# A change to a kernel

A Trainium2 kernel in Tile. Each change is traced through the code before it is run; then its result is given, and at the end why.

## The inputs

From the reference program:

~~~python
D_MODEL = 1024
BATCH = 1
SEQ = 256
DEPTH = 2
MIX_WIDTH = D_MODEL
N_HEADS = 8
QK_NOPE_DIM = 64
QK_ROPE_DIM = 32
V_HEAD_DIM = 64
Q_LORA_RANK = 384
KV_LORA_RANK = 256
ATTN_WIDTH = N_HEADS * V_HEAD_DIM
ROPE_THETA = 10000.0
Q_BLOCK = 128
CONV_WIDTH = MIX_WIDTH - ATTN_WIDTH
CONV_GROUPS = 8
CONV_K = 3
PROJ_SPLITS = (Q_LORA_RANK, KV_LORA_RANK, QK_ROPE_DIM, CONV_WIDTH, CONV_WIDTH, CONV_WIDTH)
PROJ_WIDTH = sum(PROJ_SPLITS)
D_FF = 2816
FFN_RESIDUAL = 0.5
N_MOD = 9
EPS = 1e-6
kernel_name = "hybrid_mla_shortconv_macaron_adaln"
_drawn_inputs = setup_inputs
def setup_inputs(seed: int = 0) -> dict:
    key = jax.random.key(seed)
    ks = iter(jax.random.split(key, 32))
    L, D = DEPTH, D_MODEL
    def nrm(shape, scale):
        return jax.random.normal(next(ks), shape, jnp.float32) * scale
    def gain(shape):
        return 1.0 + nrm(shape, 0.05)
    x = nrm((BATCH, SEQ, D), 1.0)
    c = nrm((BATCH, D), 1.0)
    offset = jax.random.randint(next(ks), (BATCH, 1), 0, 4096, dtype=jnp.int32)
    positions = offset + jnp.arange(SEQ, dtype=jnp.int32)[None, :]
    return {
        "x": x, "c": c, "positions": positions,
        "w_ada": nrm((L, D, N_MOD * D), 0.3 * D ** -0.5),
        "b_ada": nrm((L, N_MOD * D), 0.01),
        "ffn1_norm": gain((L, D)),
        "ffn1_w_gu": nrm((L, D, 2 * D_FF), D ** -0.5),
        "ffn1_w_down": nrm((L, D_FF, D), D_FF ** -0.5),
        "mix_norm": gain((L, D)),
        "w_in": nrm((L, D, PROJ_WIDTH), D ** -0.5),
        "q_a_norm": gain((L, Q_LORA_RANK)),
        "w_uq": nrm((L, Q_LORA_RANK, N_HEADS * (QK_NOPE_DIM + QK_ROPE_DIM)), Q_LORA_RANK ** -0.5),
        "kv_a_norm": gain((L, KV_LORA_RANK)),
        "w_ukv": nrm((L, KV_LORA_RANK, N_HEADS * (QK_NOPE_DIM + V_HEAD_DIM)), KV_LORA_RANK ** -0.5),
        "conv_w": nrm((L, CONV_K, CONV_WIDTH), CONV_K ** -0.5),
        "attn_out_norm": gain((L, ATTN_WIDTH)),
        "conv_out_norm": gain((L, CONV_WIDTH)),
        "w_o": nrm((L, MIX_WIDTH, D), MIX_WIDTH ** -0.5),
        "ffn2_norm": gain((L, D)),
        "ffn2_w_gu": nrm((L, D, 2 * D_FF), D ** -0.5),
        "ffn2_w_down": nrm((L, D_FF, D), D_FF ** -0.5),
        "final_norm": gain((D,)),
    }
def setup_inputs(seed=0):
    import zlib
    import numpy as np
    out = dict(_drawn_inputs(seed))
    spreads = {}
    factors = {'q_a_norm': 2.984, 'ffn2_norm': 2.702}
    for name, (base, spread) in spreads.items():
        noise = np.random.default_rng([zlib.crc32(name.encode()), seed]).standard_normal(out[name].shape)
        drawn = base * np.exp(spread * noise) if base else spread * noise
        out[name] = __import__('jax').numpy.asarray(drawn.astype(out[name].dtype))
    for name, factor in factors.items():
        out[name] = (out[name] * factor).astype(out[name].dtype)
    return out
~~~

## The kernel

This version passes the check below. Parts that the changes do not touch are left out, as marked.

~~~python
import math
from contextlib import ExitStack
from fractions import Fraction
import numpy as np
import concourse.bass as bass
import concourse.tile as tile
from concourse import mybir
from concourse._compat import with_exitstack
F32 = mybir.dt.float32
F32R = mybir.dt.float32r
I32 = mybir.dt.int32
AF = mybir.ActivationFunctionType
ALU = mybir.AluOpType
AX = mybir.AxisListType
P = 128
L = 2
D = 1024
S = 256
KD = D // P
FF = 2816
NJ = FF // P
H = 8
QR = 384
KVR = 256
AW = 512
CW = 512
EPS = 1e-6
CH = 16 * P
NA = 72
SCALE = 96.0 ** -0.5
# ... lines 31 to 36 left out
C_MASK = 0
C_ID = 384
C_W = 512
O_FREQ = L * SM_L + 8
O_SGN = O_FREQ + 1
O_HPI = O_FREQ + 2
O_EPS = O_FREQ + 3
SM_W = O_FREQ + 4
# ... lines 45 to 72 left out
def _const_cols():
# ... lines 74 to 78 left out
    c[:, 3] = EPS
    return c
@with_exitstack
def trunk(ctx: ExitStack, tc, x_d, c_d, pos_d, small_d, cst_d, ada_d, gu1_d, dn1_d, win_d, up_d, wo_d, gu2_d, dn2_d, out_d):
    nc = tc.nc
    one = ctx.enter_context(tc.tile_pool(name="one", bufs=1))
    wp = ctx.enter_context(tc.tile_pool(name="wp", bufs=3))
# ... lines 86 to 92 stand in the diff
        return f"{s}_{uid[0]}"
    def f32(ap):
        return ap.bitcast(F32)
    def ps_tile():
        return psp.tile([P, 2, 512], F32, tag="ps", name=nm("ps"))
    def work(shape, tag, bufs=2, dt=F32):
        return wk.tile(shape, dt, tag=tag, name=nm(tag), bufs=bufs)
    x = one.tile([P, KD, S], F32, name="x")
    cb = one.tile([P, D], F32, name="cb")
    small = one.tile([P, SM_W], F32, name="small")
    cst = one.tile([P, C_W], F32, name="cst")
    uH = one.tile([P, KD, S + 2], F32R, name="uH")
    uL = one.tile([P, KD, S], F32R, name="uL")
    ones = one.tile([P, P], F32, name="ones")
    tq = one.tile([P, S], F32, name="tq")
    tk = one.tile([P, S], F32, name="tk")
    pi = one.tile([P, 32], I32, name="pi")
    nc.sync.dma_start(pi, pos_d)
# ... lines 111 to 117 stand in the diff
        return small[:, l * SM_L + off:l * SM_L + off + n]
    O_N = {0: NA, 1: NA + 8, 2: NA + 16}
    O_QN, O_KVN, O_CW, O_AN, O_CN = NA + 24, NA + 27, NA + 29, NA + 41, NA + 45
    mods = [one.tile([P, NA], F32, name=f"mod{l}") for l in range(L)]
    order = [(l, t) for l in range(L) for t in ADA_ORDER]
    ada_pos = [0]
    ada_tiles = []
    def ada_load(upto):
        while len(ada_tiles) < min(upto, len(order) // 2):
            c = len(ada_tiles)
            a = wk.tile([P, 2, D], F32, tag="ada", name=nm("ada"), bufs=2)
            nc.sync.dma_start(a.rearrange("p a b -> p (a b)"), ada_d[order[2 * c][0], c % (NA // 2)])
            ada_tiles.append(a)
    def ada(n):
        for _ in range(n):
            i = ada_pos[0]
            if i >= len(order):
                break
            ada_pos[0] += 1
            l, t = order[i]
            ada_load(i // 2 + 1)
            a = ada_tiles[i // 2][:, i % 2, :]
            nc.vector.tensor_tensor_reduce(out=a, in0=a, in1=cb, scale=1.0, scalar=sm(l, t),
                                           op0=ALU.mult, op1=ALU.add, accum_out=mods[l][:, t:t + 1])
        ada_load(ada_pos[0] // 2 + 1)
    stream = []
# ... lines 144 to 152 stand in the diff
    raws = []
    parts = []
    done = set()
    taken = [0]
    def fetch(upto):
        while len(raws) < min(upto, len(stream)):
            raw = wp.tile([P, CH], F32, tag="raw", name=nm("raw"), bufs=3)
            nc.sync.dma_start(raw[:, :stream[len(raws)][1]], stream[len(raws)][0])
            raws.append(raw)
    def split_next(limit):
        i = len(parts)
        if i >= min(limit, len(stream)) or (i >= 3 and i - 3 not in done):
            return None
        fetch(i + 1)
        n, cuts = stream[i][1], stream[i][2]
        hi = wp.tile([P, CH], F32R, tag="hi", name=nm("hi"), bufs=3)
        lo = wp.tile([P, CH], F32R, tag="lo", name=nm("lo"), bufs=3)
        raw = raws[i]
        parts.append((hi, lo))
        c = n // cuts
        zs = [slice(q * c, (q + 1) * c) for q in range(cuts)]
        def sub(z):
            nc.vector.tensor_tensor(lo[:, z], raw[:, z], f32(hi[:, z]), ALU.subtract)
        def hi_():
# ... lines 177 to 196 stand in the diff
        wh = hi[:, t * P:(t + 1) * P]
        wl = lo[:, t * P:(t + 1) * P]
        nc.tensor.matmul(dst[:, :n], wh, aH[:, :n], start=first, stop=False, skip_group_check=True)
        nc.tensor.matmul(dst[:, :S], wh, aL, start=False, stop=False, skip_group_check=True)
        nc.tensor.matmul(dst[:, :n], wl, aH[:, :n], start=False, stop=last, skip_group_check=True)
    class Stat:
# ... lines 203 to 239 stand in the diff
            self.l, self.sub = l, sub
            self.gs = work([P, 8], "gs", 2)
            self.stat = Stat(D)
        def shift(self, k, n=1):
            return mods[self.l][:, 3 * self.sub * 8 + k:3 * self.sub * 8 + k + n]
        def scales(self, k, n):
            m0 = (3 * self.sub + 1) * 8 + k
            nc.vector.scalar_tensor_tensor(self.gs[:, k:k + n], mods[self.l][:, m0:m0 + n], 1.0,
                                           sm(self.l, O_N[self.sub] + k, n), ALU.add, ALU.mult)
        def prepare(self):
            self.scales(0, KD)
            hcol = uH[:, :, S:S + 1].squeeze(2)
# ... lines 252 to 274 stand in the diff
            b = work([P, 2], "gb", 2)
            nc.vector.tensor_reduce(b, pg[:, :, S:S + 2], AX.X, ALU.add)
            g2 = work([P, 2, S], "g2", 2)
# ... lines 278 to 302 stand in the diff
            ro = rope()
            run(ro[:12])
# ... lines 305 to 348 stand in the diff
                z = slice((j % 2) * S, (j % 2 + 1) * S)
                todo.append((j, pts[j // 2][:, 0, z], pts[j // 2][:, 1, z], None))
# ... lines 351 to 358 stand in the diff
                    mm3(pt[:, h, :], w, 2 * k + h, uH[:, k, :], uL[:, k, :], k == 0, k == KD - 1, 0 if first else 2)
            while len(todo) > 1:
                evac(todo.pop(0), 0, None)
            n = ada0 + n_gu * (j - j0 + 1) // (NJ - j0) - ada_pos[0]
            sp = split_next(taken[0] + 2)
# ... lines 364 to 485 stand in the diff
            for k in range(2):
                vs = slice(1024 + k * 512, 1024 + (k + 1) * 512)
                nc.tensor.matmul(pv[:, tb, :], ckvH[:, k, z], wu[0][:, vs], start=(k == 0), stop=False)
# ... lines 489 to 622 stand in the diff
            ops.append(lambda: f(*a))
        ts = nc.vector.tensor_scalar
        stt = nc.vector.scalar_tensor_tensor
        def w(tag, bufs):
            return one.tile([P, 32], F32, name=nm("ro"))
        ang = w("cc", 3)
# ... lines 629 to 638 left out
        for i, e in enumerate((20, 9)):
# ... lines 640 to 642 left out
            cp = _parts(c, (9, 20))
            rnd(k, n, float(np.float32(float(c / TWO_PI))))
            dst = tot if i == 0 else r
# ... lines 646 to 662 left out
        sc = drp.tile([3, P, 32], F32, name="sc")
# ... lines 664 to 666 left out
        def spread():
# ... lines 668 to 671 left out
            for q, t in enumerate((1, 2, 1, 2, 0, 0, 0, 0)):
                nc.gpsimd.dma_start(tk[16 * q:16 * q + 16, :], v[t])
        ops.append(spread)
        return ops
    fin = Stat(D)
    pre = Pre(0, 0)
# ... lines 678 to 693 stand in the diff
        nc.sync.dma_start(out_d[:, m, :], y)
def _tiles(w):
    k, m = w.shape[-2:]
    w = w.reshape(w.shape[:-2] + (k // P, P, m // P, P))
    return np.swapaxes(w, -3, -2)
# ... lines 699 to 705 stand in the diff
        for name in ("b_ada", "ffn1_norm", "mix_norm", "ffn2_norm", "q_a_norm", "kv_a_norm"):
            cols.append(a[name][l].reshape(-1, P).T)
        for j in range(3):
            cols.append(a["conv_w"][l, j].reshape(-1, P).T)
        for name in ("attn_out_norm", "conv_out_norm"):
            cols.append(a[name][l].reshape(-1, P).T)
# ... lines 712 to 727 left out
    kv, kpe, q = w[:, :, QR:QR + KVR], w[:, :, QR + KVR:QR + KVR + 32], w[:, :, :QR]
# ... lines 729 to 735 left out
    t = t.transpose(0, 2, 1, 3, 4).reshape(L, 9, 16, P, P)
    g["win"] = np.ascontiguousarray(t.transpose(0, 1, 3, 2, 4).reshape(L, 9, P, CH))
    uk = a["w_ukv"].reshape(L, 2, P, H, 128)
    nope = uk[..., :64].reshape(L, 2, P, 4, P).transpose(0, 2, 3, 1, 4).reshape(L, P, 1024)
    v = uk[..., 64:].reshape(L, 2, P, 512).transpose(0, 2, 1, 3).reshape(L, P, 1024)
    uq = a["w_uq"].reshape(L, 3, P, H, 96)
# ... lines 742 to 748 stand in the diff
_INS = ("x", "c", "pos", "small", "cst", "ada", "gu1", "dn1", "win", "up", "wo", "gu2", "dn2")
def kernel(**inputs):
    import concourse.bacc as bacc
    from concourse.bass_utils import run_bass_kernel_spmd
    g = _layout({k: np.asarray(v) for k, v in inputs.items()})
    nc = bacc.Bacc("TRN2", target_bir_lowering=False, num_devices=1)
    arrays, args = {}, []
    for name in _INS:
        arrays[f"in_{name}"] = g[name]
        args.append(nc.dram_tensor(f"in_{name}", g[name].shape, mybir.dt.from_np(g[name].dtype), kind="ExternalInput").ap())
# ... lines 759 to 764 left out
~~~

## The check

Each version is built for the chip and then run in the instruction-level simulator with its race detector on. The run must end, and the outputs must be finite and agree with the reference within bounds. A version can fail by a data race, a semaphore race, a deadlock, NaN or inf, wrong values, a read of memory that it has not written, or a refusal by the build. The simulator fills memory that was never written with NaN and refuses most reads of bytes that still belong to an earlier tile. Tile gives a tile its slot at its first write; tiles of one tag take their slots in the order in which the code first writes them, while other ready work may be reordered; a deadlock over slots is found when the kernel is built. The race detector takes semaphore waits and drains, with what follows from them, as order. Queue order serves between TensorE's matmuls and transposes, except in the row-tile case below; on another engine it does not order a compute instruction's write after an earlier compute instruction's read, whatever the distance. It also counts as data races, when nothing orders them, two engines on one PSUM bank and 32-partition quadrant, reads included; two matmuls from different row tiles of one tiling mode into one bank and quadrant; and two Pool instructions in which different Q7 cores both read or both write the same 16 partitions, the cores being counted from each operand's start partition. A wait on an engine's compute instruction covers its earlier compute instructions. Most reads of SBUF or PSUM bytes last written under another tensor's name are refused, padding included.

## Change 1, to the kernel above

~~~diff
--- before.py
+++ after.py
@@ -86,7 +86,7 @@
     wk = ctx.enter_context(tc.tile_pool(name="wk", bufs=2))
     drp = ctx.enter_context(tc.tile_pool(name="drp", bufs=1, space=bass.MemoryType.DRAM))
     psp = ctx.enter_context(tc.tile_pool(name="psp", bufs=4, space=bass.MemoryType.PSUM))
-    ctx.enter_context(tc.manual_schedule(engines={mybir.EngineType.PE, mybir.EngineType.SP, mybir.EngineType.Pool, mybir.EngineType.DVE, mybir.EngineType.Activation}))
+    ctx.enter_context(tc.manual_schedule())
     uid = [0]
     def nm(s):
         uid[0] += 1
@@ -111,7 +111,8 @@
     nc.sync.dma_start(small, small_d)
     nc.sync.dma_start(x[:, 0:4, :], x_d[:, 0:4, :])
     nc.sync.dma_start(x[:, 4:8, :], x_d[:, 4:8, :])
-    nc.sync.dma_start(cb, c_d.partition_broadcast(P))
+    c1 = one.tile([1, D], F32, tag="aH", name="c1")
+    nc.sync.dma_start(c1, c_d)
     nc.gpsimd.memset(ones, 1.0)
     nc.gpsimd.memset(tq[0:64, :], 1.0)
     def sm(l, off, n=1):
@@ -144,9 +145,9 @@
     for l in range(L):
         stream += [(gu1_d[l, j], CH, 2) for j in range(NJ)]
         stream += [(dn1_d[l, j], CH, 2) for j in range(11)]
-        up = [(up_d[l, :, CH + 768 * q:CH + 768 * (q + 1)], 768, 1) for q in range(4)]
+        up = [(up_d[l, :, a:a + n], n, 2) for a, n in ((0, CH), (CH, 1536), (CH + 1536, 768), (CH + 2304, 768))]
         wi = [(win_d[l, j], CH, 2) for j in range(9)]
-        stream += wi[0:4] + [(up_d[l, :, 0:CH], CH, 2)] + up[0:1] + wi[4:6] + up[1:2] + wi[6:9] + up[2:4]
+        stream += wi[0:3] + up[0:2] + wi[3:4] + up[2:3] + wi[4:5] + up[3:4] + wi[5:9]
         stream += [(wo_d[l, j], CH, 2) for j in range(4)]
         stream += [(gu2_d[l, j], CH, 2) for j in range(NJ)]
         stream += [(dn2_d[l, j], CH, 2) for j in range(11)]
@@ -177,20 +178,27 @@
             for z in zs:
                 nc.scalar.activation(hi[:, z], raw[:, z], AF.Copy)
         return [hi_] + [lambda z=z: sub(z) for z in zs]
-    def chunk(ahead=2):
+    def chunk():
         i = taken[0]
         taken[0] += 1
-        while True:
-            t = split_next(i + 1 + ahead)
-            if t is None:
-                break
-            for f in t:
-                f()
         assert len(parts) > i
         fetch(min(i + 4, len(parts) + 3))
         return parts[i]
-    def finish(i=None):
-        done.add(taken[0] - 1 if i is None else i)
+    def finish():
+        done.add(taken[0] - 1)
+    jobs = []
+    def run(fs):
+        for f in fs or []:
+            f()
+    def job(*stages):
+        jobs.append(list(stages))
+    def step(*more):
+        live = jobs + [list(m) for m in more if m]
+        jobs.clear()
+        while live:
+            for j in live:
+                j.pop(0)()
+            live = [j for j in live if j]
     def mm3(dst, w, t, aH, aL, first, last, ext=0):
         hi, lo = w
         n = S + ext
@@ -203,37 +211,40 @@
         def __init__(self, n):
             self.acc = None
             self.n = n
-        def add(self, src):
+            self.sq = []
+        def square(self, src):
+            t = work([P, S], "sq" if self.acc else "acc", 3)
+            nc.scalar.activation(t, src, AF.Square)
             if self.acc is None:
-                self.acc = work([P, S], "acc", 2)
-                nc.scalar.activation(self.acc, src, AF.Square)
+                self.acc = t
             else:
-                sq = work([P, S], "sq", 2)
-                nc.scalar.activation(sq, src, AF.Square)
-                nc.vector.tensor_tensor(self.acc, self.acc, sq, ALU.add)
-        def rstd(self, tag, bufs=1, fill=None):
+                self.sq.append(t)
+        def add(self):
+            for t in self.sq:
+                nc.vector.tensor_tensor(self.acc, self.acc, t, ALU.add)
+            self.sq = []
+        def rstd(self, r):
             ps = ps_tile()[:, 0, :S]
             nc.tensor.matmul(ps, ones, self.acc, start=True, stop=True)
             y = work([P, S], "rs_y", 1)
-            nc.scalar.activation(y, ps, AF.Abs_reciprocal_sqrt, scale=1.0 / self.n, bias=small[:, O_EPS:O_EPS + 1])
             me = work([P, S], "rs_me", 1)
-            nc.vector.tensor_scalar(me, ps, 1.0 / self.n, EPS, ALU.mult, ALU.add)
-            if fill is not None:
-                fill()
             a = work([P, S], "rs_a", 1)
-            nc.vector.scalar_tensor_tensor(a, y, -0.5, y, ALU.mult, ALU.mult)
-            nc.vector.tensor_tensor(a, a, me, ALU.mult)
-            r = work([P, S], tag, bufs)
-            nc.vector.scalar_tensor_tensor(r, a, 1.5, y, ALU.add, ALU.mult)
-            return r
+            def guess():
+                nc.scalar.activation(y, ps, AF.Abs_reciprocal_sqrt, scale=1.0 / self.n, bias=small[:, O_EPS:O_EPS + 1])
+                nc.vector.tensor_scalar(me, ps, 1.0 / self.n, EPS, ALU.mult, ALU.add)
+            def newton():
+                nc.vector.scalar_tensor_tensor(a, y, -0.5, y, ALU.mult, ALU.mult)
+                nc.vector.tensor_tensor(a, a, me, ALU.mult)
+                nc.vector.scalar_tensor_tensor(r, a, 1.5, y, ALU.add, ALU.mult)
+            return [guess, newton]
     def warm(src, func):
         nc.scalar.activation(work([P, 1], "warm", 2), src, func)
-    def split(dH, dL, src, scale=None):
+    def hi_of(dH, src, scale=1.0):
+        nc.scalar.activation(dH, src, AF.Copy, scale=scale)
+    def lo_of(dL, dH, src, scale=None):
         if scale is None:
-            nc.scalar.activation(dH, src, AF.Copy)
             nc.vector.tensor_tensor(dL, src, f32(dH), ALU.subtract)
         else:
-            nc.scalar.activation(dH, src, AF.Copy, scale=scale)
             nc.vector.scalar_tensor_tensor(dL, src, scale, f32(dH), ALU.mult, ALU.subtract)
     class Pre:
         def __init__(self, l, sub):
@@ -252,23 +263,28 @@
             lcol = uH[:, :, S + 1:S + 2].squeeze(2)
             nc.scalar.activation(hcol, self.shift(0, KD), AF.Copy)
             nc.vector.tensor_tensor(lcol, self.shift(0, KD), f32(hcol), ALU.subtract)
-        def tile(self, k):
-            split(uH[:, k, :S], uL[:, k, :], x[:, k, :], self.gs[:, k:k + 1])
-            self.stat.add(x[:, k, :])
+        def stages(self, ks):
+            def hi():
+                for k in ks:
+                    hi_of(uH[:, k, :S], x[:, k, :], self.gs[:, k:k + 1])
+                for k in ks:
+                    self.stat.square(x[:, k, :])
+            def lo():
+                for k in ks:
+                    lo_of(uL[:, k, :], uH[:, k, :S], x[:, k, :], self.gs[:, k:k + 1])
+                self.stat.add()
+            return [hi, lo]
     def gate(l, sub, f):
         g = work([P, 8], "gate", 2)
         m0 = (3 * sub + 2) * 8
         nc.vector.tensor_scalar(g, mods[l][:, m0:m0 + 8], 1.0, f, ALU.add, ALU.mult)
         return g
+    def residual(src, m, g):
+        nc.vector.scalar_tensor_tensor(x[:, m, :], src, g[:, m:m + 1], x[:, m, :], ALU.mult, ALU.add)
     def ffn(l, sub, pre, nxt, n_gu, n_dn, first=False):
-        if True:
-            ffn_body(l, sub, pre, nxt, n_gu, n_dn, first)
-    def run(fs):
-        for f in fs or []:
-            f()
-    def ffn_body(l, sub, pre, nxt, n_gu, n_dn, first):
+        step()
         def start(j, pg, pu, r):
-            sg = work([P, S], "sg", 2)
+            sg = work([P, S], "cc", 3)
             if first:
                 nc.scalar.activation(sg, pg, AF.Silu)
                 return lambda: nc.vector.tensor_tensor(sg, pu, sg, ALU.mult), sg
@@ -278,25 +294,20 @@
             nc.vector.tensor_tensor(g2, pg[:, :, :S], r.unsqueeze(1).to_broadcast([P, 2, S]), ALU.mult)
             nc.scalar.activation(sg, g2[:, 0, :], AF.Silu, bias=b[:, 0:1])
             return (lambda: nc.vector.scalar_tensor_tensor(sg, g2[:, 1, :], b[:, 1:2], sg, ALU.add, ALU.mult)), sg
-        def hi_act(j, sg):
-            nc.scalar.activation(aH[:, j, :], sg, AF.Copy)
-        def lo_act(j, sg):
-            nc.vector.tensor_tensor(aL[:, j, :], sg, f32(aH[:, j, :]), ALU.subtract)
         def evac(e, n_ada, sp):
-            sp = sp or [None, None, None]
-            if sp[0]:
-                sp[0]()
+            sp = sp or [lambda: None] * 3
+            sp[0]()
             if e is None:
                 ada(n_ada)
-                run([f for f in sp[1:] if f])
+                run(sp[1:])
                 return
             mul, sg = start(*e)
             ada(n_ada)
-            run(sp[1:2] if sp[1] else [])
+            sp[1]()
             mul()
-            hi_act(e[0], sg)
-            run(sp[2:3] if sp[2] else [])
-            lo_act(e[0], sg)
+            hi_of(aH[:, e[0], :], sg)
+            sp[2]()
+            lo_of(aL[:, e[0], :], aH[:, e[0], :], sg)
         j0 = 0
         todo = []
         if first:
@@ -305,44 +316,50 @@
             ro = ro[12:]
             xr = one.tile([P, NJ, S], F32, tag="aL", name=nm("xr"))
             for k in range(KD):
-                pre.stat.add(x[:, k, :])
-            nc.scalar.activation(cb, cb, AF.Silu)
+                pre.stat.square(x[:, k, :])
+                pre.stat.add()
+            cp = ps_tile()
+            for q in range(2):
+                nc.tensor.matmul(cp[:, q, :], ones[0:1, :], c1[:, q * 512:(q + 1) * 512], start=True, stop=True)
+            nc.scalar.activation(cb, cp.rearrange("p a b -> p (a b)"), AF.Silu)
             ada_load(1)
             fetch(1)
-            r = pre.stat.rstd("r", fill=lambda: ada(1))
+            r = work([P, S], "r", 1)
+            guess, newton = pre.stat.rstd(r)
+            guess()
+            ada(1)
+            newton()
+            ada(1)
             pts = [ps_tile() for _ in range(4)]
-            ada(1)
             for k in range(KD):
+                ada_load(k + 2)
+                fetch(k + 2)
                 nc.vector.tensor_tensor(xr[:, k, :], x[:, k, :], r, ALU.mult)
                 pre.scales(k, 1)
-                hf = work([P, S], "sg", 2)
+                hf = work([P, S], "cc", 3)
                 nc.vector.tensor_scalar(hf, xr[:, k, :], pre.gs[:, k:k + 1], pre.shift(k), ALU.mult, ALU.add)
-                nc.scalar.activation(uH[:, k, :S], hf, AF.Copy)
+                hi_of(uH[:, k, :S], hf)
                 sp = split_next(k + 1)
                 sp[0]()
-                if k + 1 < KD:
-                    ada_load(k + 2)
-                    fetch(k + 2)
-                    ada(1)
-                nc.vector.tensor_tensor(uL[:, k, :], hf, f32(uH[:, k, :S]), ALU.subtract)
-                run(sp[1:2])
-                if k + 1 < KD:
-                    ada(1)
-                run(sp[2:])
+                sp[1]()
+                lo_of(uL[:, k, :], uH[:, k, :S], hf)
+                sp[2]()
                 run(ro[:5])
                 ro = ro[5:]
-                w = chunk(0)
+                if k + 1 < KD:
+                    ada(2)
+                w = chunk()
                 for j in range(8):
                     for h in range(2):
                         mm3(pts[j // 2][:, h, (j % 2) * S:(j % 2 + 1) * S], w, 2 * j + h, uH[:, k, :], uL[:, k, :],
                             k == 0 and j % 2 == 0, k == KD - 1)
                 finish()
             nc.sync.dma_start(cst, cst_d)
+            run(ro)
             j0 = 8
         aH = one.tile([P, NJ, S], F32R, tag="aH", name=nm("aH"))
         aL = one.tile([P, NJ, S], F32R, tag="aL", name=nm("aL"))
         if first:
-            run(ro)
             run(split_next(taken[0] + 1))
             run(split_next(taken[0] + 2))
             for j in range(8):
@@ -351,8 +368,7 @@
         r = None
         ada0 = ada_pos[0]
         for j in range(j0, NJ):
-            w = chunk(0)
-            fetch(taken[0] + 3)
+            w = chunk()
             pt = ps_tile()
             for k in range(KD):
                 for h in range(2):
@@ -364,122 +380,130 @@
             evac(todo.pop(0) if todo else None, n, sp)
             finish()
             if r is None and not first:
-                r = pre.stat.rstd("r")
+                r = work([P, S], "r", 1)
+                run(pre.stat.rstd(r))
             todo.append((j, pt[:, 0, :S], pt[:, 1, :S], None) if first else (j, pt, None, r))
         ada0 = ada_pos[0]
-        for m in range(KD):
-            ps = ps_tile()[:, 0, :S]
-            for k in range(NJ):
-                t = m * NJ + k
-                if t % 16 == 0:
-                    w = chunk(0)
-                    fetch(taken[0] + 3)
-                    n = max(0, ada0 + n_dn * min(t // 16 + 1, 9) // 9 - ada_pos[0])
-                    if todo:
-                        evac(todo.pop(0), n, split_next(taken[0] + 2))
-                        warm(small[:, O_EPS:O_EPS + 1], AF.Abs_reciprocal_sqrt)
-                    else:
-                        run(split_next(taken[0] + 2))
-                        ada(n)
-                    if t == 0:
-                        g = gate(l, sub, 0.5)
-                        if nxt is not None:
-                            nxt.prepare()
-                mm3(ps, w, t % 16, aH[:, k, :], aL[:, k, :], k == 0, k == NJ - 1)
-                if t % 16 == 15:
-                    finish()
-            nc.vector.scalar_tensor_tensor(x[:, m, :], ps, g[:, m:m + 1], x[:, m, :], ALU.mult, ALU.add)
-            if nxt is not None:
-                nxt.tile(m)
-            else:
-                fin.add(x[:, m, :])
+        for t in range(KD * NJ):
+            m, k = divmod(t, NJ)
+            if t % 16 == 0:
+                w = chunk()
+                n = max(0, ada0 + n_dn * min(t // 16 + 1, 9) // 9 - ada_pos[0])
+                sp = split_next(taken[0] + 2) or [lambda: None] * 3
+                if t == 0:
+                    evac(todo.pop(0), n, sp)
+                    warm(small[:, O_EPS:O_EPS + 1], AF.Abs_reciprocal_sqrt)
+                    g = gate(l, sub, 0.5)
+                    if nxt is not None:
+                        nxt.prepare()
+                else:
+                    step([sp[0], sp[1]], [lambda: ada(n)])
+            elif t % 16 == 8:
+                step([sp[2]] if t > 16 else None)
+            if k == 0:
+                ps = ps_tile()[:, 0, :S]
+            mm3(ps, w, t % 16, aH[:, k, :], aL[:, k, :], k == 0, k == NJ - 1)
+            if t % 16 == 15:
+                finish()
+            if k == NJ - 1:
+                tail = nxt.stages([m]) if nxt is not None else [lambda m=m: fin.square(x[:, m, :]), fin.add]
+                job(lambda ps=ps, m=m: residual(ps, m, g), *tail)
+        step()
     def mixer(l, pre, nxt):
         mf = one.tile([P, NJ, S], F32, tag="aH", name=nm("mf"))
         mr = one.tile([P, NJ, S], F32R, tag="aL", name=nm("mr"))
-        ckv, cq, kp, conv, V, K = mf[:, 0:2], mf[:, 2:5], mf[:, 0], mf[:, 5:9], mf[:, 9:13], mf[:, 13:21]
+        ckv, cq, conv, V, K = mf[:, 0:2], mf[:, 2:5], mf[:, 5:9], mf[:, 9:13], mf[:, 13:21]
         attn = mf[:, 0:4]
         ckvH, ckvL, cqH, cqL = mr[:, 0:2], mr[:, 2:4], mr[:, 4:7], mr[:, 7:10]
         atH, atL, cvH, cvL = mr[:, 0:4], mr[:, 10:14], mr[:, 14:18], mr[:, 18:22]
         Vv = V.rearrange("p a b -> p (a b)")
         ident = cst[:, C_ID:C_ID + P]
-        st = {"r": None, "n": 0}
-        def proj2():
-            w = chunk()
-            pt = ps_tile()
-            for i in range(2):
-                for k in range(KD):
-                    mm3(pt[:, i, :], w, i * KD + k, uH[:, k, :], uL[:, k, :], k == 0, k == KD - 1, 2)
-            finish()
-            if st["r"] is None:
-                st["r"] = pre.stat.rstd("r")
+        mask = cst[:, C_MASK:C_MASK + 384]
+        skv, sq_, scv, sat = Stat(KVR), Stat(QR), Stat(CW), Stat(AW)
+        r = work([P, S], "r", 1)
+        def ahead():
+            return split_next(taken[0] + 2)
+        def proj(pt, w, i):
+            for k in range(KD):
+                mm3(pt[:, i, :], w, i * KD + k, uH[:, k, :], uL[:, k, :], k == 0, k == KD - 1, 2)
+        def scaled(pt):
             b = work([P, 2], "pb", 4)
-            nc.vector.tensor_reduce(b, pt[:, :, S:S + 2], AX.X, ALU.add)
             g2 = work([P, 2, S], "g2", 2)
-            nc.vector.tensor_tensor(g2, pt[:, :, :S], st["r"].unsqueeze(1).to_broadcast([P, 2, S]), ALU.mult)
-            return [(g2[:, i, :], b[:, i:i + 1]) for i in range(2)]
+            def f():
+                nc.vector.tensor_reduce(b, pt[:, :, S:S + 2], AX.X, ALU.add)
+                nc.vector.tensor_tensor(g2, pt[:, :, :S], r.unsqueeze(1).to_broadcast([P, 2, S]), ALU.mult)
+            return f, [(g2[:, i, :], b[:, i:i + 1]) for i in range(2)]
         def plain(dst, gb):
             nc.scalar.activation(dst, gb[0], AF.Identity, bias=gb[1])
-        skv, sq_, scv, sat = Stat(KVR), Stat(QR), Stat(CW), Stat(AW)
-        part = {}
-        def conv_in(gb):
-            i, s = divmod(st["n"], 3)
-            st["n"] += 1
-            if s == 0:
-                part["c"] = work([P, S], "cc", 3)
-                plain(part["c"], gb)
-            elif s == 1:
-                cp = work([P, S + 2], "cpad", 2)
-                nc.gpsimd.memset(cp[:, 0:2], 0.0)
-                nc.vector.scalar_tensor_tensor(cp[:, 2:], gb[0], gb[1], part["c"], ALU.add, ALU.mult)
-                wc = [sm(l, O_CW + 4 * q + i) for q in range(3)]
-                y = work([P, S], "cy", 2)
-                nc.scalar.activation(y, cp[:, 0:S], AF.Copy, scale=wc[0])
-                nc.vector.scalar_tensor_tensor(y, cp[:, 1:S + 1], wc[1], y, ALU.mult, ALU.add)
-                nc.vector.scalar_tensor_tensor(y, cp[:, 2:S + 2], wc[2], y, ALU.mult, ALU.add)
-                part["y"] = y
-            else:
-                nc.vector.scalar_tensor_tensor(conv[:, i, :], gb[0], gb[1], part["y"], ALU.add, ALU.mult)
-                scv.add(conv[:, i, :])
-        def conv2():
-            for gb in proj2():
-                conv_in(gb)
-            if l == 0:
-                ada(2)
-        def cq_in(i, gb):
+        def normed(src, i, off, r_, dH, dL):
+            n = work([P, S], "nt", 2)
+            return [lambda: nc.vector.scalar_tensor_tensor(n, src[:, i, :], sm(l, off + i), r_, ALU.mult, ALU.mult),
+                    lambda: hi_of(dH[:, i, :], n), lambda: lo_of(dL[:, i, :], dH[:, i, :], n)]
+        def both(a, b):
+            return [lambda f=f, g=g: (f(), g()) for f, g in zip(a, b)]
+        w = chunk()
+        pt = ps_tile()
+        proj(pt, w, 0)
+        r_job = pre.stat.rstd(r)
+        proj(pt, w, 1)
+        finish()
+        step(ahead())
+        f, gb = scaled(pt)
+        def ckv_act(gb=gb):
+            for i in range(2):
+                plain(ckv[:, i, :], gb[i])
+            for i in range(2):
+                skv.square(ckv[:, i, :])
+        job(*r_job, f, ckv_act, skv.add)
+        w = chunk()
+        pt = ps_tile()
+        proj(pt, w, 0)
+        step(ahead())
+        proj(pt, w, 1)
+        finish()
+        rkv = work([P, S], "rh", 2)
+        kv_job = skv.rstd(rkv)
+        f, gb = scaled(pt)
+        def cq_act(i, gb):
             plain(cq[:, i, :], gb)
-            sq_.add(cq[:, i, :])
-            split(cqH[:, i, :], cqL[:, i, :], cq[:, i, :], sm(l, O_QN + i))
-        for i, gb in enumerate(proj2()):
-            plain(ckv[:, i, :], gb)
-            skv.add(ckv[:, i, :])
-        for i, gb in enumerate(proj2()):
-            cq_in(i, gb)
-        rkv = skv.rstd("rh", 2)
-        gb = proj2()
-        cq_in(2, gb[0])
-        kp = work([P, S], "cv", 2)
-        plain(kp, gb[1])
+            sq_.square(cq[:, i, :])
+            hi_of(cqH[:, i, :], cq[:, i, :], sm(l, O_QN + i))
+        def cq_lo(i):
+            lo_of(cqL[:, i, :], cqH[:, i, :], cq[:, i, :], sm(l, O_QN + i))
+            sq_.add()
+        job(*kv_job, *both(normed(ckv, 0, O_KVN, rkv, ckvH, ckvL), normed(ckv, 1, O_KVN, rkv, ckvH, ckvL)))
+        job(f, lambda gb=gb: (cq_act(0, gb[0]), cq_act(1, gb[1])), lambda: (cq_lo(0), cq_lo(1)))
+        w = chunk()
+        pt = ps_tile()
+        proj(pt, w, 0)
+        step(ahead())
+        proj(pt, w, 1)
+        finish()
+        f, gb = scaled(pt)
+        kp = work([P, S], "cc", 3)
         kt = work([P, S], "cy", 2)
-        nc.vector.tensor_tensor(kt[64:128, :], kp[0:64, :], tk[0:64, :], ALU.mult)
-        nc.vector.tensor_tensor(kp[64:128, :], kp[64:128, :], tk[64:128, :], ALU.mult)
-        nc.vector.tensor_tensor(kt[64:128, :], kt[64:128, :], kp[64:128, :], ALU.add)
-        for i in range(2):
-            n = work([P, S], "nt", 2)
-            nc.vector.scalar_tensor_tensor(n, ckv[:, i, :], sm(l, O_KVN + i), rkv, ALU.mult, ALU.mult)
-            split(ckvH[:, i, :], ckvL[:, i, :], n)
-        nc.scalar.activation(K[64:128, :, :], kt[64:128, :].unsqueeze(1).to_broadcast([64, H, S]), AF.Copy)
-        conv2()
-        rq = sq_.rstd("rh", 2)
-        tqr = work([P, S], "tqr", 1)
-        nc.vector.tensor_tensor(tqr, tq, rq, ALU.mult)
+        def kpe():
+            nc.vector.tensor_tensor(kt[64:128, :], kp[0:64, :], tk[0:64, :], ALU.mult)
+            nc.vector.tensor_tensor(kp[64:128, :], kp[64:128, :], tk[64:128, :], ALU.mult)
+            nc.vector.tensor_tensor(kt[64:128, :], kt[64:128, :], kp[64:128, :], ALU.add)
+        job(f, lambda gb=gb: (cq_act(2, gb[0]), plain(kp, gb[1])), lambda: cq_lo(2), kpe,
+            lambda: nc.scalar.activation(K[64:128, :, :], kt[64:128, :].unsqueeze(1).to_broadcast([64, H, S]), AF.Copy))
         wu = chunk()
         pn = ps_tile()
         for i in range(4):
             dst = pn[:, i // 2, (i % 2) * S:(i % 2 + 1) * S]
             for k in range(2):
                 mm3(dst, wu, 2 * i + k, ckvH[:, k, :], ckvL[:, k, :], k == 0, k == 1)
-        for e in range(2):
-            nc.scalar.activation(K[0:64, e::2, :], pn[64 * e:64 * e + 64].rearrange("p a (b s) -> p (a b) s", s=S), AF.Copy)
+        step(ahead())
+        rq = work([P, S], "rh", 2)
+        tqr = work([P, S], "tqr", 1)
+        q_job = sq_.rstd(rq)
+        job(*q_job, lambda: nc.vector.tensor_tensor(tqr, tq, rq, ALU.mult), lambda: warm(rq[:, 0:1], AF.Exp))
+        def k_evac():
+            for e in range(2):
+                nc.scalar.activation(K[0:64, e::2, :], pn[64 * e:64 * e + 64].rearrange("p a (b s) -> p (a b) s", s=S),
+                                     AF.Copy)
+        job(k_evac)
         pv = ps_tile()
         for tb in range(2):
             z = slice(tb * P, (tb + 1) * P)
@@ -489,134 +513,190 @@
                 nc.tensor.matmul(pv[:, tb, :], ckvH[:, k, z], wu[1][:, vs], start=False, stop=False)
                 nc.tensor.matmul(pv[:, tb, :], ckvL[:, k, z], wu[0][:, vs], start=False, stop=(k == 1))
         finish()
-        nc.scalar.activation(Vv, pv.rearrange("p a b -> p (a b)"), AF.Copy)
-        hd = [dict() for _ in range(H)]
-        wq = [None]
+        step()
+        job(lambda: nc.scalar.activation(Vv, pv.rearrange("p a b -> p (a b)"), AF.Copy))
+        hd = [dict() for _ in range(4)]
         SL = (slice(0, 128), slice(128, 384))
-        def q_part(h):
-            if h % 2 == 0:
-                wq[0] = (chunk(), taken[0] - 1)
-            d = hd[h]
-            d["ps"] = ps_tile()
-            q = d["ps"][:, 1, :]
-            for k in range(3):
-                mm3(q, wq[0][0], (h % 2) * 3 + k, cqH[:, k, :], cqL[:, k, :], k == 0, k == 2)
-            if h % 2 == 1:
-                finish(wq[0][1])
-            d["q"] = work([P, S], "qh", 2)
-            nc.vector.tensor_tensor(d["q"], q[:, :S], tqr, ALU.mult)
-        def s_part(h):
-            d = hd[h]
-            sc, q = d["ps"][:, 0, :], d["q"]
-            nc.tensor.matmul(sc[:, SL[0]], q[:, 0:128], K[:, h, 0:128], start=True, stop=True)
-            nc.tensor.matmul(sc[:, SL[1]], q[:, 128:256], K[:, h, :], start=True, stop=True, skip_group_check=True)
-            e = d["e"] = work([P, 384], "e", 3)
-            mx = work([P, 2], "mx", 2)
-            ls = work([P, 2], "ls", 2)
-            for b in range(2):
-                nc.vector.tensor_tensor_reduce(out=e[:, SL[b]], in0=sc[:, SL[b]], in1=cst[:, C_MASK:C_MASK + 384][:, SL[b]],
-                                               scale=SCALE, scalar=-3.0e38, op0=ALU.add, op1=ALU.max,
-                                               accum_out=mx[:, b:b + 1])
-            nc.vector.tensor_scalar(mx, mx, -1.0, None, ALU.mult)
-            for b in range(2):
-                nc.scalar.activation(e[:, SL[b]], e[:, SL[b]], AF.Exp, bias=mx[:, b:b + 1], accum_out=ls[:, b:b + 1])
-            nc.vector.reciprocal(ls, ls)
-            for b in range(2):
-                nc.vector.tensor_scalar(e[:, SL[b]], e[:, SL[b]], ls[:, b:b + 1], None, ALU.mult)
-        def t_part(h):
-            d = hd[h]
-            pt = d["ps"][:, 1, :]
-            for b in range(3):
-                nc.tensor.transpose(pt[:, b * P:(b + 1) * P], d["e"][:, b * P:(b + 1) * P], ident)
-            d["pT"] = work([P, 384], "pT", 2)
-            nc.scalar.activation(d["pT"], pt[:, 0:384], AF.Copy)
-        def av_part(h):
-            d = hd[h]
-            o = (h % 2) * 64
-            av = d["ps"][o:o + 64, 0, :]
-            pT = d["pT"]
-            nc.tensor.matmul(av[:, 0:256], Vv[:, h * 64:(h + 1) * 64], pT[:, 0:256], start=True, stop=False,
-                             skip_group_check=True)
-            nc.tensor.matmul(av[:, 128:256], Vv[:, 512 + h * 64:512 + (h + 1) * 64], pT[:, 256:384], start=False,
-                             stop=True, skip_group_check=True)
-            nc.scalar.activation(attn[o:o + 64, h // 2, :], av[:, :S], AF.Copy)
-            if h % 2 == 1:
-                sat.add(attn[:, h // 2, :])
+        def q_part(p, w, o):
+            ps = ps_tile()
+            for e in range(2):
+                for k in range(3):
+                    mm3(ps[:, e, :], w, o + e * 3 + k, cqH[:, k, :], cqL[:, k, :], k == 0, k == 2)
+            q = hd[p]["q"] = work([P, 2, S], "qh", 2)
+            return lambda: nc.vector.tensor_tensor(q, ps[:, :, :S], tqr.unsqueeze(1).to_broadcast([P, 2, S]), ALU.mult)
+        def s_part(p):
+            d = hd[p]
+            ps = d["ps"] = ps_tile()
+            for e in range(2):
+                q = d["q"][:, e, :]
+                nc.tensor.matmul(ps[:, e, SL[0]], q[:, 0:128], K[:, 2 * p + e, 0:128], start=True, stop=True)
+                nc.tensor.matmul(ps[:, e, SL[1]], q[:, 128:256], K[:, 2 * p + e, :], start=True, stop=True,
+                                 skip_group_check=True)
+            ex = d["e"] = work([P, 2, 384], "e", 2)
+            mx = work([P, 4], "mx", 2)
+            ls = work([P, 4], "ls", 2)
+            eb = [(e, b, 2 * e + b) for e in range(2) for b in range(2)]
+            def top():
+                for e, b, i in eb:
+                    nc.vector.tensor_tensor_reduce(out=ex[:, e, SL[b]], in0=ps[:, e, SL[b]], in1=mask[:, SL[b]],
+                                                   scale=SCALE, scalar=-3.0e38, op0=ALU.add, op1=ALU.max,
+                                                   accum_out=mx[:, i:i + 1])
+                nc.vector.tensor_scalar(mx, mx, -1.0, None, ALU.mult)
+            def exps():
+                for e, b, i in eb:
+                    nc.scalar.activation(ex[:, e, SL[b]], ex[:, e, SL[b]], AF.Exp, bias=mx[:, i:i + 1],
+                                         accum_out=ls[:, i:i + 1])
+                if p == 3:
+                    warm(ls[:, 0:1], AF.Abs_reciprocal_sqrt)
+            def norm():
+                nc.vector.reciprocal(ls, ls)
+                for e, b, i in eb:
+                    nc.vector.tensor_scalar(ex[:, e, SL[b]], ex[:, e, SL[b]], ls[:, i:i + 1], None, ALU.mult)
+            return [top, exps, norm]
+        def t_part(p):
+            d = hd[p]
+            ps = d["ps"]
+            for e in range(2):
+                for b in range(3):
+                    z = slice(b * P, (b + 1) * P)
+                    nc.tensor.transpose(ps[:, e, z], d["e"][:, e, z], ident)
+            pT = d["pT"] = work([P, 2, 384], "pT", 1)
+            return lambda: nc.scalar.activation(pT, ps[:, :, 0:384], AF.Copy)
+        def av_part(p):
+            d = hd[p]
+            ps = d["ps"]
+            for e in range(2):
+                h = 2 * p + e
+                av = ps[64 * e:64 * e + 64, 0, :]
+                pT = d["pT"][:, e, :]
+                nc.tensor.matmul(av[:, 0:256], Vv[:, h * 64:(h + 1) * 64], pT[:, 0:256], start=True, stop=False,
+                                 skip_group_check=True)
+                nc.tensor.matmul(av[:, 128:256], Vv[:, 512 + h * 64:512 + (h + 1) * 64], pT[:, 256:384], start=False,
+                                 stop=True, skip_group_check=True)
+            def out():
+                nc.scalar.activation(attn[:, p, :], ps[:, 0, :S], AF.Copy)
+                sat.square(attn[:, p, :])
+            return [out, sat.add]
+        part = {}
+        def conv_job(n, gb):
+            i, s = divmod(n, 3)
+            if s == 0:
+                c_ = part[i] = work([P, S], "cc", 3)
+                return [lambda: plain(c_, gb)]
+            if s == 1:
+                c_ = part[i]
+                cp = work([P, S + 2], "cpad", 2)
+                y = part[i] = work([P, S], "cy", 2)
+                wc = [sm(l, O_CW + 4 * q + i) for q in range(3)]
+                nc.gpsimd.memset(cp[:, 0:2], 0.0)
+                def fir():
+                    nc.vector.scalar_tensor_tensor(y, cp[:, 1:S + 1], wc[1], y, ALU.mult, ALU.add)
+                    nc.vector.scalar_tensor_tensor(y, cp[:, 2:S + 2], wc[2], y, ALU.mult, ALU.add)
+                return [lambda: None,
+                        lambda: nc.vector.scalar_tensor_tensor(cp[:, 2:], gb[0], gb[1], c_, ALU.add, ALU.mult),
+                        lambda: nc.scalar.activation(y, cp[:, 0:S], AF.Copy, scale=wc[0]), fir]
+            y = part[i]
+            return [lambda: nc.vector.scalar_tensor_tensor(conv[:, i, :], gb[0], gb[1], y, ALU.add, ALU.mult),
+                    lambda: scv.square(conv[:, i, :]), scv.add]
+        cn = [0]
+        def conv_done(pt):
+            f, gb = scaled(pt)
+            a = conv_job(cn[0], gb[0])
+            b = conv_job(cn[0] + 1, gb[1])
+            cn[0] += 2
+            merged = []
+            for q in range(max(len(a), len(b))):
+                merged += [[x_[q] for x_ in (a, b) if q < len(x_)]]
+            job(f, *[lambda fs=fs: run(fs) for fs in merged])
+        def ada2():
+            return [lambda: ada(1), lambda: ada(1)] if l == 0 else None
+        def conv2(mid=None):
+            w = chunk()
+            pt = ps_tile()
+            proj(pt, w, 0)
+            step(ahead(), ada2())
+            if mid is not None:
+                mid()
+            proj(pt, w, 1)
+            finish()
+            conv_done(pt)
+        def q_unit(p, w, o):
+            f = q_part(p, w, o)
+            step()
+            job(f)
+        wq = chunk()
+        q_unit(0, wq, 0)
+        q_unit(1, wq, 6)
+        finish()
+        step(ahead())
+        s0 = s_part(0)
+        job(*s0)
+        conv2()
+        for p in range(4):
+            f = t_part(p)
+            step()
+            job(f)
+            if p == 3:
+                break
+            s1 = s_part(p + 1)
+            step()
+            job(*s1)
+            o = av_part(p)
+            step()
+            job(*o)
+            if p < 2:
+                w = chunk()
+                q_unit(p + 2, w, 0)
+                finish()
+                step(ahead())
+            conv2()
+        def last_av():
+            o = av_part(3)
+            step()
+            job(*o)
+        conv2(last_av)
+        rat = work([P, S], "rh", 2)
+        rcv = work([P, S], "rh", 2)
         def head_norm(r_, src, off, dH, dL):
-            for i in range(4):
-                n = work([P, S], "nt", 2)
-                nc.vector.scalar_tensor_tensor(n, src[:, i, :], sm(l, off + i), r_, ALU.mult, ALU.mult)
-                split(dH[:, i, :], dL[:, i, :], n)
-        acc = []
-        wo = {}
-        def wo_part(half, m, zH, zL):
-            if not acc:
-                acc.extend([ps_tile(), ps_tile()])
-            if m % 4 == 0:
-                wo["w"] = chunk()
-            dst = acc[m // 4][:, (m % 4) // 2, (m % 2) * S:(m % 2 + 1) * S]
-            for k in range(4):
-                mm3(dst, wo["w"], (m % 4) * 4 + k, zH[:, k, :], zL[:, k, :],
-                    half == 0 and k == 0 and m % 2 == 0, half == 1 and k == 3)
-            if m % 4 == 3:
-                finish()
-            if half == 1 and m % 2 == 1:
-                for q in (m - 1, m):
-                    dst = acc[q // 4][:, (q % 4) // 2, (q % 2) * S:(q % 2 + 1) * S]
-                    nc.vector.scalar_tensor_tensor(x[:, q, :], dst, g[:, q:q + 1], x[:, q, :], ALU.mult, ALU.add)
-                    nxt.tile(q)
-        q_part(0)
-        conv2()
-        s_part(0)
-        q_part(1)
-        conv2()
-        t_part(0)
-        s_part(1)
-        q_part(2)
-        av_part(0)
-        conv2()
-        t_part(1)
-        s_part(2)
-        q_part(3)
-        av_part(1)
-        conv2()
-        conv2()
-        t_part(2)
-        s_part(3)
-        q_part(4)
-        av_part(2)
-        s_part(4)
-        q_part(5)
-        t_part(3)
-        rcv = scv.rstd("rh", 2)
-        head_norm(rcv, conv, O_CN, cvH, cvL)
-        s_part(5)
-        av_part(3)
-        q_part(6)
-        t_part(4)
-        s_part(6)
-        av_part(4)
-        q_part(7)
-        t_part(5)
-        s_part(7)
-        av_part(5)
+            st = [normed(src, i, off, r_, dH, dL) for i in range(2)]
+            out = both(*st)
+            st = [normed(src, i, off, r_, dH, dL) for i in range(2, 4)]
+            return out + both(*st)
+        def at_mm():
+            a_job = sat.rstd(rat)
+            job(*a_job, *head_norm(rat, attn, O_AN, atH, atL))
+        w = chunk()
+        pt = ps_tile()
+        step(ahead(), ada2())
+        proj(pt, w, 0)
+        at_mm()
+        step()
+        proj(pt, w, 1)
+        finish()
+        conv_done(pt)
+        acc = [ps_tile(), ps_tile()]
         g = gate(l, 1, 1.0)
         nxt.prepare()
-        wo_part(0, 0, cvH, cvL)
-        wo_part(0, 1, cvH, cvL)
-        t_part(6)
-        wo_part(0, 2, cvH, cvL)
-        av_part(6)
-        t_part(7)
-        wo_part(0, 3, cvH, cvL)
-        av_part(7)
-        for m in range(4, KD):
-            wo_part(0, m, cvH, cvL)
-            if m == 5:
-                rat = sat.rstd("rh", 2)
-        head_norm(rat, attn, O_AN, atH, atL)
-        for m in range(KD):
-            wo_part(1, m, atH, atL)
+        for half, (zH, zL) in enumerate(((atH, atL), (cvH, cvL))):
+            for m in range(KD):
+                if m % 4 == 0:
+                    w = chunk()
+                for k in range(4):
+                    dst = acc[m // 4][:, (m % 4) // 2, (m % 2) * S:(m % 2 + 1) * S]
+                    mm3(dst, w, (m % 4) * 4 + k, zH[:, k, :], zL[:, k, :],
+                        half == 0 and k == 0 and m % 2 == 0, half == 1 and k == 3)
+                if m % 4 == 3:
+                    finish()
+                step(ahead())
+                if half == 0 and m == 3:
+                    c_job = scv.rstd(rcv)
+                    job(*c_job, *head_norm(rcv, conv, O_CN, cvH, cvL))
+                if half == 1 and m % 2 == 1:
+                    def res(m=m, a=acc[m // 4][:, (m % 4) // 2, :]):
+                        residual(a[:, 0:S], m - 1, g)
+                        residual(a[:, S:2 * S], m, g)
+                    job(res, *nxt.stages([m - 1, m]))
+        step()
     def rope():
         ops = []
         def do(f, *a):
@@ -678,16 +758,17 @@
     for l in range(L):
         p1, p2 = Pre(l, 1), Pre(l, 2)
         if l == 0:
-            ffn(l, 0, pre, p1, 24, 15, first=True)
+            ffn(l, 0, pre, p1, 24, 12, first=True)
         else:
-            ffn(l, 0, pre, p1, 21, 17)
+            ffn(l, 0, pre, p1, 22, 14)
         mixer(l, p1, p2)
         pre = Pre(l + 1, 0) if l + 1 < L else None
         if l == 0:
-            ffn(l, 2, p2, pre, 23, 17)
+            ffn(l, 2, p2, pre, 24, 12)
         else:
-            ffn(l, 2, p2, pre, 0, 0)
-    r = fin.rstd("r")
+            ffn(l, 2, p2, pre, 8, 0)
+    r = work([P, S], "r", 1)
+    run(fin.rstd(r))
     for m in range(KD):
         y = work([P, S], "cc", 3)
         nc.vector.scalar_tensor_tensor(y, x[:, m, :], small[:, L * SM_L + m:L * SM_L + m + 1], r, ALU.mult, ALU.mult)
@@ -699,7 +780,7 @@
 def _layout(a):
     g = {}
     g["x"] = np.ascontiguousarray(a["x"][0].T.reshape(KD, P, S).transpose(1, 0, 2))
-    g["c"] = np.ascontiguousarray(a["c"][0])
+    g["c"] = np.ascontiguousarray(a["c"])
     g["pos"] = np.ascontiguousarray(np.broadcast_to(a["positions"][0].reshape(8, 32), (16, 8, 32)).reshape(P, 32))
     cols = []
     for l in range(L):
@@ -742,7 +823,7 @@
     uq = np.concatenate([uq, uq[..., 80:96], uq[..., 64:80]], axis=-1)
     uq = uq.transpose(0, 2, 3, 1, 4).reshape(L, P, 24 * P)
     g["up"] = np.ascontiguousarray(np.concatenate([nope, v, uq], axis=2))
-    t = _tiles(a["w_o"]).reshape(L, 2, 4, KD, P, P)[:, ::-1]
+    t = _tiles(a["w_o"]).reshape(L, 2, 4, KD, P, P)
     t = t.transpose(0, 1, 3, 2, 4, 5).reshape(L, 4, 16, P, P)
     g["wo"] = np.ascontiguousarray(t.transpose(0, 1, 3, 2, 4).reshape(L, 4, P, CH))
     return g
~~~

### Trace

1. Hunks in order.
- `manual_schedule()` loses its engine set.
- `cb` is no longer loaded by DMA. `c1` [1, D] is loaded under tag "aH", and `cb` comes from two K=1 matmuls plus Silu.
- The weight stream is reordered and `up` is recut.
- `chunk` no longer splits. `job`/`step` defer emission.
- `Stat` splits into `square`/`add`, and `rstd` returns closures.
- In `ffn`, `sg` and `hf` move to tag "cc", and the residual is deferred.
- `mixer` is rewritten by head pairs with deferred conv jobs.
- The `ada` counts change, and so do the layouts of `c` and `wo`.

2. `c1`. `c_d` is now [1, 1024], matching `c1`. The matmul `ones[0:1, :]` × `c1[:, q*512:...]` writes [128, 512] fp32 per bank. `xr` uses "aL", and `aH` is first written in `evac`, after both reads of `c1`, so that slot is free in time. `cp` is read by the Silu before the four `pts` are first written.

3. `ada` counts, assuming `ADA_ORDER` (left out) runs in order of use, 144 entries in all.
- First part: 2 + 7×2 = 16.
- FFN1 of layer 0 adds 24, giving 40. `nxt.prepare()` needs columns up to 39 and follows the last `evac`.
- The down part adds 12, giving 52.
- The mixer calls `ada2` in `conv2` five times (one, three in the loop, `last_av`) plus once at the end. That is 12, giving 64, which is what `prepare` for sub 2 needs.
- FFN2 adds 24 (88; layer 1 needs 72+16) and 12 (100).
- Layer 1 FFN1 adds 22 at gate/up (122 ≥ 112) and 14 (136 = 72+64).
- The last FFN adds 8, giving 144, before its gate.

In the down loop `n` is added at t=0 through `evac` and at later chunks through `step`. The counts meet every need.

4. FFN down splitting. At t=0 `evac` runs `sp[0..2]`. At t=8 the step gets None. For t≥16, `sp[0]` and `sp[1]` run at the chunk start and `sp[2]` eight tiles later, the last at t=168. At the chunk with index i, `taken` is i+1 and the limit is i+3, so it splits i+2, which needs i−1 done; that holds. On leaving the FFN, parts cover two mixer chunks. The deferred residual holds at most two PSUM tiles of four.

5. Mixer chunks, relative index c, with parts = 2 at entry.
- c0 (wi0): finish, `ahead` splits c2.
- c1 (wi1): `ahead` splits c3 (c0 done).
- c2: splits c4.
- c3 (up0): splits c5.
- c4 (`wq`, 1536 columns; tiles 0..11): finish, then splits c6.
- c5 (wi3, conv): splits c7.
- p=0: c6 (up2), finish, splits c8; c7 (wi4) splits c9.
- p=1: c8 (up3) splits c10; c9 (wi5) splits c11.
- p=2: c10 splits c12.
- `last_av`: c11 splits c13.
- c12 splits c14.
- wo c13: m=0 splits c15. m=1,2 give None (limit 16). m=3 after finish has `taken` 14 and limit 16, so None. c14 at m=4 splits c16, and so on.

The order matches the stream and `assert len(parts) > i` holds.

6. Are deferred producers emitted before their readers?
- `job(*r_job, f, ckv_act, skv.add)` is flushed by the step in c1, before `skv.rstd`.
- The kv and cq jobs are flushed in c2, before the `wu` matmuls read `ckvH`.
- The third job is flushed by the step after `pn`, before `sq_.rstd`.
- `tqr` and `k_evac` are flushed after `pv`.
- `q_unit(0)` flushes `Vv`, `q_unit(1)` flushes q0, and the next step flushes q1.
- s0 is flushed in `conv2` before `t_part(0)`.
- In the loop, `t_part`, `s_part` and `av_part` are each followed by a flush before their consumers. For p=3 the `pT` job is flushed by the step inside `conv2`, before `mid`.
- The final step in c12 flushes `last_av`'s job before `sat.rstd`, and the following `step()` writes `atH`.
- The last conv job is flushed at m=0. `scv.rstd` at m=3 is flushed at m=4, before half 1.

Every reader comes after its producer.

7. Conv pairing. The pairs are (0,1), (2,3), (4,5) and so on.
- Pair (s0,s1): a = [plain c], b = [None, stt cp, act y, fir]. `c_` is written in stage 0 and read in stage 1.
- Pair (s2,s0): `y` comes from the earlier job.
- Pair (s1 of i, s2 of i), n=4,5: a = [None, cp, y-copy, fir], b = [stt conv reading `y`, square, add]. Merged stage 0 runs a[0], which is None, and then b[0], `scalar_tensor_tensor(conv[:, i, :], gb[0], gb[1], y, ...)`.

Here `y = part[1]` is the "cy" tile just created in `conv_job(4)`. Its first write is a[2], the `activation(y, cp[:, 0:S], Copy)`, two stages later. So the conv output of i=1 reads `y` before any instruction has written it, in emission order.

8. Does the pairing really occur? `cn` starts at 0 and goes up by 2 per chunk. `divmod(4,3)` = (1,1) and `divmod(5,3)` = (1,2). The old `conv_in` used the same `divmod(n, 3)` sequentially, so the tile order is unchanged. `a` is built before `b`, so `part[1]` is already `y`. The merge zips by q with no offset for b. No line delays b. The same happens at n=10,11 for i=3. The read of the unwritten `y` occurs on every schedule.

9. How does it surface? `y` has no writer before this read. Its slot of "cy" (bufs=2) was used by `kt` and by y0, so the bytes belong to an earlier tile or were never written, and the simulator refuses such a read. Since a slot is given at the first write, the builder might instead reject a read of a tile with no slot. The printed lines do not show such a check.

10. PSUM slots before that point, four in all.
- In p=0, s0's `ps` is live until `av_part(0)` is read out.
- conv c5's `pt` is flushed at the step after `t_part(0)`.
- s1 is then live, and q2's tile comes after the av job's flush. That makes at most s0, s1, q2 and the conv tile.
- In wo there are two `acc` tiles, the last `pt` and one rstd tile.

There is no cycle here.

11. Work tags.
- "qh" (2): q2 is written after `s_part(0)` and `s_part(1)` are emitted.
- "pT" (1): pT1 is written after `av_part(0)`.
- "g2" (2) is consumed within each job.
- "acc" (3): `pre.stat`'s tile is released early, and skv, sq_ follow it, then sat and scv.
- SBUF: "e" goes from 4608 to 6144 B, "qh" gains 2 KiB, "acc" and "sq" gain 1 KiB each, "sg" and "cv" drop 4 KiB, and "pT" is unchanged. Net growth is about 1.5 KiB, and the total cannot be formed.

12. Weighing. The certain fault is in step 7: in layer 0's mixer, the third conv chunk (c9) reads `y` before its first write. Nothing certain comes earlier. A build refusal is possible, from the unwritten tile, space, or the argument-less `manual_schedule()`, but none of these is shown by the printed lines. The forecast is a read of unwritten or foreign memory.

Verdict before the run: it reads memory that it has not written, or goes out of bounds (chance of passing: 3 in 100).

### Result

The version read memory that it had not written, or went out of bounds.

~~~text
RuntimeError: Attempt to read data for sbuf tensor cy_336_3130 (id: 309) accessed memory that's potentially conflicting with
  - cy_262_2639 (line 99, id: 248)
~~~

## Trying a fix

Step 7 of the trace already found this fault. `cy_336_3130` is the `y` of `conv_job(4)`, read by the `conv_job(5)` part of the same merge; `cy_262_2639`, by a count of the names likely `kt`, is an earlier tile of "cy" whose bytes conflict. `conv_done` must delay `b`, also at 10 and 11.

~~~diff
--- before.py
+++ after.py
@@ -603,5 +603,5 @@
             f, gb = scaled(pt)
             a = conv_job(cn[0], gb[0])
-            b = conv_job(cn[0] + 1, gb[1])
+            b = [lambda: None] * (len(a) if cn[0] % 3 == 1 else 0) + conv_job(cn[0] + 1, gb[1])
             cn[0] += 2
             merged = []
~~~

For `cn[0]` 4 and 10 the four empty stages put the read of `y` after `fir`, while the other four pairs keep their stages. One `step` still drains all seven stages, so no tile outlives its former flush and `g2`, "cc" and "cy" need no more slots. No SBUF is added. The remaining risk is a second fault, a race or a slot deadlock, that this early refusal hid; the orders counted show none. Chance of passing: 83 in 100.

The patched version passed the check.

The message shows the read of `y` at pair 4, 5, and the code has the same read at 10, 11; with both delayed the check found no other fault; the patched version was not run on a chip. The empty stages cure it, since `y` is now written by the copy and `fir` before it is read. No right order is given up, since the write of `conv` must follow `fir`; the other four pairs are unchanged. That `cy_262_2639` is `kt` rests on a count of names.

## Why change 1 failed

The rule comes from the code and the check: a tile must be written before it is read, in emission order. Merging two jobs stage by stage keeps that order only if they are independent, or if the reader's stage index is above the writer's, or equal to it with the writer's closure run first, as `a` runs before `b` here. `conv_job(5)` takes its `y` from `conv_job(4)`, so the first condition does not hold, and in the failing version neither did the others.

The original kernel was safe because `conv_in` emitted each stage whole before the next call.

A chip would be harmed too (not run). By the code, `conv[:, 1, :]` and `conv[:, 3, :]` would be computed from stale bytes instead of the filter output.

The trace in hindsight. Step 7 decided it; step 8 confirmed the pairing.

False steps:
- Step 6: "The final step in c12 flushes `last_av`'s job". It is the first of c12's two steps, `step(ahead(), ada2())`.
- Step 6: "Every reader comes after its producer". The read of `y` does not; step 7 shows it.
- Step 10: "q2's tile comes after the av job's flush". `q_part` emits its matmuls before the `step()` in `q_unit` that flushes that job. s0, s1 and q2 are live together, three of four slots.

Step 9 named two earlier users of the slot, `kt` and y0; the message names one tile, by the count of names `kt`.

Step 3 rested on the left-out `ADA_ORDER`. The patched version passed, which settles the doubts of step 12 about space and `manual_schedule()`, and bears out the `ada` counts.

To carry over. When sequential stages become deferred closures merged by stage index, list every pair that can be merged. Check whether one member reads a tile that its partner writes only at a later stage index, or at the same index but after the read.
